# A change to a kernel

A Trainium2 kernel in raw Bass. Each change is traced through the code before it is run; then its result is given, and at the end why.

## The inputs

From the reference program:

~~~python
D_MODEL = 1024
BATCH = 1
SEQ = 256
DEPTH = 2
DEC_BATCH = 8
DEC_SEQ = 1
PAST_LEN = 2048
PAGE_SIZE = 128
N_GROUP_HEADS = 4
HEAD_DIM = 64
GROUP_W = N_GROUP_HEADS * HEAD_DIM
MIX_W = 4 * GROUP_W
CONV_K = 31
GLA_LR = 16
GLA_TAU = 16.0
GLA_CHUNK = 16
RET_CHUNK = 128
FOX_BLOCK = 128
D_FF = 2816
N_EXPERTS = 8
TOP_K = 2
D_EXPERT = 3584
EPS = 1e-6
IN_SPLITS = (GROUP_W, GROUP_W,
             GROUP_W, GROUP_W, GROUP_W, N_GROUP_HEADS,
             GROUP_W, GROUP_W, GROUP_W, GLA_LR, GROUP_W,
             GROUP_W, GROUP_W, GROUP_W, GROUP_W)
IN_COLS = 13 * GROUP_W + N_GROUP_HEADS + GLA_LR
kernel_name = 'hybrid_conv_fox_gla_retnet_adaln_decoder_step'
~~~

The reference program's inputs, by name, type and shape:

~~~text
x_prompt: float32 [1, 256, 1024]
x_sample: float32 [8, 1, 1024]
c_prompt: float32 [1, 1024]
c_sample: float32 [8, 1024]
state_conv: float32 [2, 8, 30, 256]
cache_k: float32 [160, 2, 128, 4, 64]
cache_v: float32 [160, 2, 128, 4, 64]
cache_logf: float32 [160, 2, 128, 4]
state_gla: float32 [2, 8, 4, 64, 64]
state_ret: float32 [2, 8, 4, 64, 64]
page_table: int32 [8, 16]
w_in: float32 [2, 1024, 3348]
w_out: float32 [2, 1024, 1024]
conv_w: float32 [2, 31, 256]
conv_b: float32 [2, 256]
conv_ln_g: float32 [2, 256]
conv_ln_b: float32 [2, 256]
fox_qn_g: float32 [2, 64]
fox_kn_g: float32 [2, 64]
fox_fb: float32 [2, 4]
gla_w_gate2: float32 [2, 16, 256]
gla_b_gate: float32 [2, 256]
gla_norm_g: float32 [2, 256]
ret_norm_g: float32 [2, 256]
norm1_g: float32 [2, 1024]
norm2_g: float32 [2, 1024]
w_ada: float32 [2, 1024, 6144]
b_ada: float32 [2, 6144]
ffn_w1: float32 [1, 1024, 2816]
ffn_w3: float32 [1, 1024, 2816]
ffn_w2: float32 [1, 2816, 1024]
moe_router: float32 [1, 1024, 8]
moe_w1: float32 [1, 8, 1024, 3584]
moe_w3: float32 [1, 8, 1024, 3584]
moe_w2: float32 [1, 8, 3584, 1024]
~~~

## The kernel

This version passes the check below. Parts that the changes do not touch are left out, as marked.

~~~python
from contextlib import ExitStack
import concourse.bass as bass
import numpy as np
from concourse import mybir
F32 = mybir.dt.float32
F32R = mybir.dt.float32r
I32 = mybir.dt.int32
U32 = mybir.dt.uint32
U8 = mybir.dt.uint8
ALU = mybir.AluOpType
ACT = mybir.ActivationFunctionType
AX = mybir.AxisListType
P = 128
DM = 1024
KC = DM // P
NP = 256
NS = 8
T = NP + NS
L = 2
NH, HD = 4, 64
GW = NH * HD
KW = 31
LR = 16
# ... lines 24 to 34 left out
NSLOT = 6
SHIFT = 4
NLOW = 4
COLS = 512
GRP = 32
NG = P // GRP
ZT = {'ca': 0, 'cg': 2, 'fq': 4, 'fk': 6, 'fv': 8, 'ff': 10, 'gq': 11, 'gk': 13, 'gv': 15,
      'glr': 17, 'go': 18, 'rq': 20, 'rk': 22, 'rv': 24, 'rg': 26}
NZ = 28
# ... lines 44 to 71 left out
STREAM = [(k, 0, i) for k in range(2) for i in range(2)]
# ... lines 73 to 82 left out
FB = [(j * COLS, min(COLS, DFF - j * COLS)) for j in range(-(-DFF // COLS))]
NFB = len(FB)
PW = PIECE // KC
FSTREAM = []
# ... lines 87 to 94 left out
PAIRS = [p for p in FSTREAM if p[0] == 'w1']
# ... lines 96 to 111 stand in the diff
         ('rms2', 'a')]
JPOS = {n: i for i, (n, _) in enumerate(JOBS)}
NJ = len(JOBS)
NBANK = 6
def job_no(l, name):
    return l * NJ + JPOS[name]
# ... lines 118 to 129 left out
for _l in range(L):
    ROWS_OF.append([('ada', _l, i) for i in range(ADA1, NADA)])
# ... lines 132 to 141 stand in the diff
    return [j] if j[0] == 'ada' else [('v', j[1], 2 * j[2]), ('v', j[1], 2 * j[2] + 1)]
# ... lines 143 to 153 stand in the diff
    return order
# ... lines 155 to 157 left out
def host_constants():
# ... lines 159 to 168 left out
    swap = np.zeros((P, P), f)
# ... lines 170 to 198 left out
def trunk_kernel(nc, xT, cT, vt, consts, conv_in, gla_in, ret_in, ptr, cache_k, cache_v, cache_logf,
# ... lines 200 to 202 left out
    with ctx:
# ... lines 204 to 208 left out
        def sbe(name, shape, dt=F32):
            return early.enter_context(nc.sbuf_tensor(name, shape, dt))
# ... lines 211 to 213 left out
        X = sb("X", [P, KC, T])
# ... lines 215 to 218 left out
        R = sb("R", [P, T])
        G2 = sb("G2", [LR, L, GW])
# ... lines 221 to 228 left out
        Z = sbe("Z", [P, NZ, T])
        ROWS = sbe("ROWS", [P, 2, COLS])
        PR = sbe("PR", [P, NH * P])
        UP = sbe("UP", [P, 2, KW - 1 + NP])
        UB = sbe("UB", [P, 2, NS, KW])
        TMK = sbe("TMK", [P, 2, GW])
# ... lines 235 to 240 stand in the diff
        RN = ST[:, 0:4 * T].rearrange("p (c t) -> p c t", c=4)
        SQ = RN
        def c_(name, rows=P, a=0, b=None):
            o, w = CCOL[name]
            return C[0:rows, o + a:o + (w if b is None else b)]
        def v_(l, name, i=0, n=1):
            return VT[:, l, VCOL[name] + i:VCOL[name] + i + n]
        ident, ones, heads = c_('ident'), c_('ones'), c_('heads')
        def slot(n):
            return ring_low[:, n, :] if n < NLOW else ring_high[:, n - NLOW, :]
        scr = slot(NSLOT)
# ... lines 252 to 255 left out
        PS = scr[:, 0:NH * 3 * P].rearrange("p (h c) -> p h c", h=NH)
        VE = scr[0:NS, 0:2048].rearrange("p (h b v) -> p h b v", h=NH, b=NS)
        WX = [scr[:, 512 * i:512 + 512 * i].rearrange("p (c t) -> p c t", c=2) for i in range(2)]
        EX = [scr[:, 1024 + 512 * i:1536 + 512 * i].rearrange("p (c t) -> p c t", c=2) for i in range(2)]
# ... lines 260 to 269 stand in the diff
        def halves(t, n):
            return t.rearrange("p c (b s i) -> p c b s i", s=2, i=1 << n)
        def block_sum(n):
            return halves(GSUM, n)[:, :, :, 0, (1 << n) - 1]
# ... lines 274 to 280 stand in the diff
        SR4 = SR[:, :, :].rearrange("p c (b v) -> p c b v", b=NS)
        early.close()
# ... lines 283 to 314 left out
        def small(a, n=1, rows=P):
            return SM[0:rows, a:a + n]
        EPSB = small(250)
# ... lines 318 to 333 left out
        z_ready = sem("z_ready")
        job_done = sem("job_done")
        job_read = {'a': sem("job_read_act"), 'v': sem("job_read_dve")}
        k_used = sem("k_used")
# ... lines 338 to 367 left out
        ev = {n: sem(n) for n in (
            "squares1", "h1", "q_squares", "q_sample", "fox_squares", "fox_qk", "fox_logf", "probs_max", "probs_exp", "probs",
            "row_terms", "past_totals", "max_part", "max_diag", "dec_shift", "dec_exp", "dec_sum", "dec_probs",
            "glu_gate", "glu", "conv_taps", "conv_y", "conv_sq", "conv_out", "gla_abs", "gla_ln", "gla_b", "gla_decays",
            "gla_q", "gla_kd", "gla_kexp", "gla_kq", "level_diff", "level_exp", "level_w", "ve_gla", "s_gla", "gla_sq",
            "gate_silu", "gla_cat", "rope", "ret_p", "ret_kd", "ve_ret", "s_ret", "ret_sq", "cat",
# ... lines 374 to 411 left out
            def add(self, ins):
                self.n += 1
                ins.then_inc(self.sem, 1)
            def wait(self):
                self.eng.wait_ge(self.sem, self.n)
# ... lines 417 to 424 left out
        def store(eng, dst, src):
            nstored[0] += 1
            eng.dma_start(dst, src).then_inc(stored, 16)
        @block.sync
        def _(sp):
# ... lines 430 to 469 left out
            def load_piece(e, q):
                kind, j, half = STREAM[q]
# ... lines 472 to 505 left out
        def _(pool):
            chain = Chain(pool, pool_chain)
            pool.dma_start(IDXI[:, :], ptr).then_inc(page_idx, 16)
            chain(nc.gpsimd.memset(UP[:, :, 0:KW - 1], 0.0))
            G = nc.gpsimd
            def glu(l):
                ca = Z[:, ZT['ca']:ZT['ca'] + 2, :]
# ... lines 513 to 522 stand in the diff
                t = O[:, :, 0:NP]
                for k in range(first, last):
# ... lines 525 to 528 left out
                if last == KW:
                    G.memset(small(249), 0.0).then_inc(ev["conv_taps"], 1)
# ... lines 531 to 537 stand in the diff
                        cache_logf.rearrange("n l (s t) h -> (n l s) (t h)", t=TPP),
                        bass.IndirectOffsetOnAxis(ap=IDX[:, l, b:b + 1], axis=0)).then_inc(logf_in, 16)
            for l in range(L):
                if l:
                    pool.wait_ge(ev["cat"], l)
                    pool.wait_ge(stored, 16 * STORES_PER_LAYER * l)
                    pool.wait_ge(ev["dense_out"], 1)
# ... lines 545 to 550 stand in the diff
                        u = (kind, l, b)
                        if (kind, b) == ('v', 0):
# ... lines 553 to 555 left out
                        nc.gpsimd.indirect_dma_start(
# ... lines 557 to 564 stand in the diff
        def _(pe):
            mm = nc.tensor.matmul
            emitted = {'job': 0, 'step': 0, 'closed': 0}
            def open_job(l, name):
                n = job_no(l, name)
                if n >= NBANK:
                    who, count = read_no(*divmod_job(n - NBANK))
                    pe.wait_ge(job_read[who], count)
                return psum[2 + n % NBANK]
            def close(ins):
                emitted['closed'] += 1
                ins.then_inc(job_done, 1)
            def one(l, name, lhsT, rhs, rows=P, at=0):
                b = open_job(l, name)
                n = rhs.free_size()
                close(mm(b[at:at + rows, 0:n], lhsT, rhs, start=True, stop=True))
            def norm_sum(l, name, src, squares):
                b = open_job(l, name)
                for c in range(KC):
                    pe.wait_ge(squares, l * KC + c + 1)
                    ins = mm(b[:, 0:T], ones, src[:, c, :], start=(c == 0), stop=(c == KC - 1))
                close(ins)
            def project(l, i, tiles=None):
                wait_unit(pe, ('in', l, i))
                n = sum(ZW[g] for g in ZUNITS[i])
                w = unit(('in', l, i))[:, 0:KC * n].rearrange("p (c n) -> p c n", n=n)
                for pos, (z, u, col, m) in enumerate(ZORDER):
                    if u != i or (tiles and z not in tiles):
                        continue
                    if l * NZ + pos >= 2:
                        pe.wait_ge(z_ready, l * NZ + pos - 1)
                    for c in range(KC):
                        if pos == 0:
                            pe.wait_ge(ev["h1"], l * KC + c + 1)
                        ins = mm(psum[pos % 2][0:m, 0:T], w[:, c, col:col + m], H[:, c, :],
                                 start=(c == 0), stop=(c == KC - 1))
                    ins.then_inc(z_done, 1)
            def turn(out, src, rows):
                return nc.tensor.transpose(out, src, ident[0:rows, 0:rows])
# ... lines 604 to 689 left out
            for l in range(L):
                def fill(place):
                    background(ROWS_OF[l], FILL[place][l])
# ... lines 693 to 702 left out
                fq = Z[:, ZT['fq']:ZT['fq'] + 2, :]
# ... lines 704 to 725 left out
                for i in range(4):
                    one(l, f'fn{i}', heads, SQ[:, i, :])
# ... lines 728 to 736 stand in the diff
                    b = open_job(l, f's{h}')
                    row = ident[0:NH, h:h + 1].to_broadcast([NH, P])
                    for at, qt, kt in ((0, 0, 0), (P, 1, 0), (2 * P, 1, 1)):
                        o = b[:, at:at + P]
                        mm(o, fq[s:s + HD, c, qt * P:(qt + 1) * P], fk[s:s + HD, c, kt * P:(kt + 1) * P],
                           start=True, stop=False)
# ... lines 743 to 749 stand in the diff
                    pe.wait_ge(ev["probs"], l * NH + h + 1)
# ... lines 751 to 757 left out
# ... lines 758 to 806 stand in the diff
                        b = open_job(l, f'{name}{s}')
# ... lines 808 to 813 left out
                pe.wait_ge(ev["gla_q"], l + 1)
# ... lines 815 to 837 left out
                for h in range(NH):
                    c, s = h // 2, (h % 2) * HD
                    for tt in range(2):
# ... lines 841 to 849 stand in the diff
                fill('gn')
# ... lines 851 to 862 stand in the diff
                    token_major(l, f'rkv{tt}', tt, (rk[:, 0, :], rk[:, 1, :], rv[:, 0, :], rv[:, 1, :]))
# ... lines 864 to 896 left out
                pe.wait_ge(ev["ret_sq"], l + 1)
# ... lines 898 to 912 left out
                if l % 2 == 0:
                    def dense_piece(q):
                        kind, j, i = FSTREAM[q]
# ... lines 916 to 1076 left out
        def _(act):
# ... lines 1078 to 1082 left out
            def rows(l, name):
                n = job_no(l, name)
                while True:
                    if turned[0] in turn_place and turned[0] < copied[0] and turn_place[turned[0]] <= n and (
                            copied[0] not in row_place or turn_place[turned[0]] <= row_place[copied[0]]):
                        use_rows(ROWJOBS[turned[0]])
                        turned[0] += 1
                    elif copied[0] in row_place and row_place[copied[0]] <= n:
                        copy_rows(ROWJOBS[copied[0]])
                        copied[0] += 1
                    else:
                        return
# ... lines 1095 to 1101 left out
            def use_rows(job):
                kind, l, i = job
                act.wait_ge(row_turned, RPOS[job] + 1)
                if kind == 'ada':
                    for q in range(4):
                        ins = A(MOD[:, l, 4 * i + q, :], psum[1][:, q * (NS + 1):(q + 1) * (NS + 1)], ACT.Identity,
                                bias=v_(l, 'b_ada', 4 * i + q))
# ... lines 1109 to 1114 left out
            def job(l, name):
                rows(l, name)
                act.wait_ge(job_done, job_no(l, name) + 1)
                return bank(l, name)
            def read(ins):
                ins.then_inc(job_read['a'], 1)
            def wait_read(l, name):
                act.wait_ge(job_read['a'], read_no(l, name)[1])
            def evacuate(l, i, tiles=None):
                for pos, (z, u, col, m) in enumerate(ZORDER):
                    if u == i and (not tiles or z in tiles):
                        act.wait_ge(z_done, l * NZ + pos + 1)
                        A(Z[0:m, z, :], psum[pos % 2][0:m, 0:T], ACT.Copy).then_inc(z_ready, 1)
            def log_sigmoid(x, e, ready, ready_n, exp_done, done):
                act.wait_ge(ready, ready_n)
                chain(A(e, e, ACT.Exp, scale=-1.0))
                A(e, e, ACT.Ln, bias=1.0).then_inc(done, 1)
# ... lines 1132 to 1134 left out
            for l in range(L):
                if l:
                    act.wait_ge(stored, 16 * nstored[0])
                if l:
                    for c in range(KC):
                        act.wait_ge(x_ready, c + 1)
                        A(H[:, c, :], X[:, c, :], ACT.Square).then_inc(ev["squares1"], 1)
                A(R[:, :], job(l, 'rms1')[:, 0:T], ACT.Sqrt, bias=EPSB, scale=1.0 / DM).then_inc(job_read['a'], 1)
# ... lines 1143 to 1155 left out
                A(LF[:, :], LF[:, :], ACT.Ln, bias=1.0).then_inc(ev_ffln, 1)
                act.wait_ge(z_ready, l * NZ + ZPOS[ZT['cg'] + 1] + 1)
                cg = Z[:, ZT['cg']:ZT['cg'] + 2, :]
                A(cg, cg, ACT.Sigmoid).then_inc(ev["glu_gate"], 1)
# ... lines 1160 to 1162 left out
                act.wait_ge(ev["fox_qk"], l + 1)
# ... lines 1164 to 1202 stand in the diff
                    if n == 1:
# ... lines 1204 to 1210 left out
                    A(e[:, :, :, 0, :], e[:, :, :, 0, :], ACT.Exp, scale=1.0 / 16.0).then_inc(ev["level_exp"], 1)
# ... lines 1212 to 1217 stand in the diff
                    c, s = h // 2, (h % 2) * HD
                    read(A(O[s:s + HD, c, 0:NP], job(l, f'gy{h}')[s:s + HD, 0:NP], ACT.Copy))
                for tt in range(2):
                    read(A(TMK[:, tt, :], job(l, f'gtk{tt}')[:, 0:GW], ACT.Copy))
# ... lines 1222 to 1228 stand in the diff
                    read(A(RNG[:, c, :], job(l, f'gn{c}')[:, 0:T], ACT.Sqrt, bias=EPSB, scale=1.0 / HD))
                for tt in range(2):
                    b = job(l, f'rkv{tt}')
# ... lines 1232 to 1237 stand in the diff
                    read(A(O[s:s + HD, c, 0:NP], job(l, f'ro{h}')[s:s + HD, 0:NP], ACT.Copy))
                read(A(PT[:, 0:P], job(l, 'rst')[:, 0:P], ACT.Copy))
                wait_read(l, 'rst')
# ... lines 1241 to 1253 left out
                for c in range(KC):
                    act.wait_ge(out_added, l * KC + c + 1)
                    A(Z[:, c, :], X[:, c, :], ACT.Square).then_inc(ev["squares2"], 1)
# ... lines 1257 to 1350 left out
        def _(dve):
            d = Chain(dve, dve_chain)
            V = nc.vector
            tt_, ts, stt = V.tensor_tensor, V.tensor_scalar, V.scalar_tensor_tensor
            def job(l, name):
                dve.wait_ge(job_done, job_no(l, name) + 1)
                return bank(l, name)
            def read(l, name, ins):
                ins.then_inc(job_read['v'], 1)
                dve.wait_ge(job_read['v'], read_no(l, name)[1])
            def wait_act_read(l, name):
                dve.wait_ge(job_read['a'], read_no(l, name)[1])
            def wait_z(l, g, i=None):
                dve.wait_ge(z_ready, l * NZ + ZPOS[ZT[g] + (max(ZW[g] // P - 1, 0) if i is None else i)] + 1)
            def signal(ins, name, count):
                ins.then_inc(ev[name], 1)
                dve.wait_ge(ev[name], count)
            def bmid(ap, n):
                return ap[:, None, :].to_broadcast([ap.shape[0], n, ap.shape[1]])
            def bend(ap, n):
                shape = list(ap.shape) + [n]
                return (ap[:, :, None] if len(ap.shape) == 2 else ap[:, :, :, None]).to_broadcast(shape)
# ... lines 1373 to 1394 left out
            def add_residual(l, dst, src, m, gate):
# ... lines 1396 to 1398 left out
                d.wait()
                return tt_(dst[:, NP:T], dst[:, NP:T], small(208, NS), ALU.add)
            def value_rows(v_off, signal_name, count):
                for h in range(NH):
                    v = KV8[:, v_off + h * HD:v_off + (h + 1) * HD]
                    ins = tt_(VE[:, h], bmid(v, NS), bend(ident[0:NS, 0:NS], HD), ALU.mult)
                    if h < NH - 1:
# ... lines 1406 to 1413 stand in the diff
                for c in range(2):
                    ins = stt(CAT[:, cat + c, :], O[:, c, :], v_(l, gain, c), Z[:, ZT[gate] + c, :],
                              ALU.mult, ALU.mult)
                    if c == 0:
                        d(ins)
                return ins
            V.memset(EPSB, EPS).then_inc(eps_ready, 1)
# ... lines 1421 to 1426 left out
            for l in range(L):
                if l == 0:
                    dve.wait_ge(more_consts_in, 16 * 4)
                    for c in range(KC):
                        tt_(H[:, c, :], X[:, c, :], X[:, c, :], ALU.mult).then_inc(ev["squares1"], 1)
# ... lines 1432 to 1435 left out
                def key_scores(b):
                    wait_act_read(l, f'qb{b // 2}')
                    wait_unit(dve, ('k', l, b))
                    k3 = unit(('k', l, b)).rearrange("p (t f) -> p t f", t=TPP)
                    d(tt_(k3, k3, bmid(QB[:, b, :], TPP), ALU.mult))
                    V.tensor_reduce(SC[:, b].rearrange("p h t -> p t h"),
                                    k3.rearrange("p t (h d) -> p t h d", h=NH), AX.X, ALU.add).then_inc(k_used, 1)
                wait_z(l, 'fq')
# ... lines 1444 to 1461 left out
                d.wait()
# ... lines 1463 to 1466 left out
                for i in range(2):
                    a, b = i * P, (i + 1) * P
# ... lines 1469 to 1477 stand in the diff
                for t in range(TPP - 2, -1, -1):
# ... lines 1479 to 1484 left out
                d(tt_(qk, fqk[:, 0:2, NP:T], fqk[:, 2:4, NP:T], ALU.mult))
# ... lines 1486 to 1502 stand in the diff
                sf = job(l, 'suf')[:, 0:32].rearrange("p (b h) -> p b h", b=NS)
                read(l, 'suf', tt_(PR4, PR4, bend(sf, TPP), ALU.add))
                mx = small(160, 32)
# ... lines 1506 to 1557 stand in the diff
                        ALU.subtract).then_inc(ev["level_diff"], 1)
                def weights(n):
                    e, w = halves(EX[n % 2], n), halves(WX[n % 2], n)
                    if n >= 2:
                        dve.wait_ge(job_done, job_no(l, f'lv{n - 2}1') + 1)
# ... lines 1563 to 1566 left out
                    d.wait()
# ... lines 1568 to 1575 left out
                for n in range(LEVELS):
                    difference(n)
                    if n == 1:
                        d.wait()
# ... lines 1580 to 1582 left out
                    weights(n)
# ... lines 1584 to 1589 stand in the diff
                dve.wait_ge(job_done, job_no(l, 'lv71') + 1)
                dve.wait_ge(ev["gla_decays"], l + 1)
                value_rows(GW, "ve_gla", l + 1)
# ... lines 1593 to 1608 stand in the diff
                    read(l, f'rr{i}', stt(t, job(l, f'rr{i}')[:, 0:T], sc, c_('sin'), ALU.mult, ALU.mult))
# ... lines 1610 to 1615 stand in the diff
                    d(tt_(RP(h)[:, 0:NP], b[:, 0:NP], dec[:, h, :], ALU.mult))
# ... lines 1617 to 1619 left out
                wait_act_read(l, 'rkv1')
# ... lines 1621 to 1627 left out
                dve.wait_ge(job_done, job_no(l, 'ro3') + 1)
# ... lines 1629 to 1643 left out
                for s in range(2):
# ... lines 1645 to 1651 stand in the diff
                        low_dense(q)
                dve.wait_ge(row_used, RPOS[('ada', l, NADA - 1)] + 1)
                for m in range(KC):
                    dve.wait_ge(out_done, l * KC + m + 1)
                    add_residual(l, X[:, m, :], psum[m % 2], m, 2).then_inc(out_added, 1)
                    dve.wait_ge(out_added, l * KC + m + 1)
                if l % 2 == 0:
                    norm(l, 'rms2', 'norm2', 4, 3, "h2")
                    added = 0
                    for q in range(NFP + 7):
# ... lines 1662 to 1682 left out
                        if 0 <= p < NFP and FSTREAM[p][0] == 'w2':
                            _, j, i = FSTREAM[p]
                            for m in range(4 * i, 4 * i + 4) if FB[j][1] == COLS else range(KC):
                                last = m % 4 == 3 if FB[j][1] == COLS else m == KC - 1
# ... lines 1687 to 1890 left out
~~~

## The check

Each version is built for the chip and then run in the instruction-level simulator with its race detector on. The run must end, and the outputs must be finite and agree with the reference within bounds. A version can fail by a data race, a semaphore race, a deadlock, NaN or inf, wrong values, a read of memory that it has not written, or a refusal by the build. The simulator fills memory that was never written with NaN and refuses most reads of bytes that still belong to an earlier tile.

## Change 1, to the kernel above

~~~diff
--- before.py
+++ after.py
@@ -96,16 +96,15 @@
 JOBS = [('rms1', 'a'), ('qn', 'a'), ('tqs', 'a')] + [(f'qb{i}', 'a') for i in range(4)]
 JOBS += [(f'fn{i}', 'a') for i in range(4)] + [('tkv0', 'a'), ('tkv1', 'a')]
 JOBS += [(f's{h}', 'v') for h in range(NH)]
+JOBS += [('snew', 'v'), ('suf', 'v'), ('gate0', 'v'), ('gate1', 'v'), ('mxt', 'v')]
 for _h in range(NH):
-    JOBS += [(f'pt{_h}', 'a'), (f'o{_h}', 'a')]
-JOBS += [('snew', 'v'), ('suf', 'v'), ('mxt', 'v'), ('mxb', 'v'), ('sumb', 'v')]
-JOBS += [('mean', 'v'), ('var', 'a')]
-JOBS += [('gate0', 'v'), ('gate1', 'v'), ('gtv0', 'a'), ('gtv1', 'a'), ('gts', 'a'), ('gd0', 'v'), ('gd1', 'v')]
+    JOBS += [(f'pt{_h}', 'a'), (f'o{_h}', 'a')] + ([('mxb', 'v')] if _h == 1 else [])
+JOBS += [('gtv0', 'a'), ('gtv1', 'a'), ('gts', 'a'), ('sumb', 'v'), ('gd0', 'v'), ('gd1', 'v')]
 JOBS += [(f'lv{_n}{_s}', 'v') for _n in range(LMASK) for _s in range(2)]
 JOBS += [('lv70', 'a'), ('lv71', 'a')] + [(f'gy{_h}', 'a') for _h in range(NH)] + [('gtk0', 'a'), ('gtk1', 'a'), ('gst', 'a')]
-JOBS += [('gx0', 'v'), ('gx1', 'v'), ('gs0', 'v'), ('gs1', 'v'),
-         ('gn0', 'a'), ('gn1', 'a')]
-JOBS += [(f'rr{i}', 'v') for i in range(4)] + [('rkv0', 'a'), ('rkv1', 'a'), ('rts', 'a')]
+JOBS += [('mean', 'v'), ('gx0', 'v'), ('gx1', 'v'), ('var', 'a')] + [(f'rr{i}', 'v') for i in range(4)]
+JOBS += [('gs0', 'v'), ('gs1', 'v'), ('gn0', 'a'), ('gn1', 'a')]
+JOBS += [('rkv0', 'a'), ('rkv1', 'a'), ('rts', 'a')]
 for _h in range(NH):
     JOBS += [(f'rs{_h}', 'v'), (f'ro{_h}', 'a')]
 JOBS += [('rst', 'a'), ('rx0', 'v'), ('rx1', 'v'), ('rd0', 'v'), ('rd1', 'v'), ('rn0', 'a'), ('rn1', 'a'),
@@ -132,10 +131,9 @@
     ROWS_OF[_l] += [('pv', _l, i) for i in range(NS // 2)]
     if _l + 1 < L:
         ROWS_OF[_l] += [('ada', _l + 1, i) for i in range(ADA1)]
-FILL = {'s': (16, 16), 'pt': (1, 1), 'snew': (4, 0), 'suf': (8, 1), 'mxt': (0, 6), 'mxb': (0, 0),
-        'sumb': (8, 0), 'mean': (8, 0), 'var': (0, 0), 'gate': (4, 0), 'lag': (14, 8), 'kq': (8, 8),
-        'gk': (8, 16), 'gx': (5, 8), 'gs': (4, 0), 'gn': (8, 9), 'rr': (0, 16),
-        'rope': (8, 12), 'rp': (2, 8), 'rst': (8, 8), 'rx': (8, 16), 'rd': (8, 0)}
+FILL = {'s': (16, 16), 'mxt': (8, 8), 'pt': (2, 2), 'mxb': (0, 0), 'sumb': (12, 8), 'lag': (10, 8), 'kq': (8, 8),
+        'gk': (8, 12), 'mean': (6, 6), 'gx': (6, 8), 'var': (4, 4), 'rr': (4, 8), 'gs': (6, 6), 'gn': (8, 9),
+        'rope': (8, 8), 'rp': (4, 8), 'rst': (8, 8), 'rx': (8, 12), 'rd': (8, 0)}
 ROWJOBS = ROWS_FIRST + sum(ROWS_OF, [])
 RPOS = {j: n for n, j in enumerate(ROWJOBS)}
 def row_units(j):
@@ -143,11 +141,9 @@
 def ring_units():
     order = list(ROWS_FIRST)
     for l in range(L):
-        order += [('in', l, 0), ('in', l, 1), ('in', l, 2)]
-        for b in range(NS):
-            order.append(('k', l, b))
-            if b < 5:
-                order.append(('in', l, 3 + b))
+        order += [('in', l, 0), ('in', l, 1), ('in', l, 2), ('k', l, 0), ('in', l, 3), ('k', l, 1), ('in', l, 4),
+                  ('k', l, 2), ('k', l, 3), ('in', l, 5), ('in', l, 6), ('k', l, 4), ('in', l, 7),
+                  ('k', l, 5), ('k', l, 6), ('k', l, 7)]
         for j in ROWS_OF[l]:
             order += row_units(j)
         order += [('out', l, 0), ('out', l, 1)]
@@ -235,6 +231,7 @@
         TMV = sbe("TMV", [P, 2, GW])
         PT = sbe("PT", [P, 3 * P])
         O = sbe("O", [P, 2, T])
+        KV8B = sbe("KV8B", [P, 2 * GW])
         ST = sbe("ST", [P, 4 * NS * HD])
         SG = ST[:, 0:2 * NS * HD].rearrange("p (c f) -> p c f", c=2)
         SR = ST[:, 2 * NS * HD:].rearrange("p (c f) -> p c f", c=2)
@@ -260,10 +257,9 @@
         ATT = scr[:, 2048:3072].rearrange("p (s t c i) -> p s t c i", s=2, t=2, c=2)
         ATT_OFF = scr[:, 3072:3584].rearrange("p (s c i) -> p s c i", s=2, c=2)
         TA = [scr[:, 512 * i:512 + 512 * i] for i in range(2)]
-        TA2 = scr[:, 1024:1024 + 2 * T].rearrange("p (c t) -> p c t", c=2)
-        GM = scr[:, 0:2 * T].rearrange("p (c t) -> p c t", c=2)
-        GA = scr[:, 2 * T:4 * T].rearrange("p (c t) -> p c t", c=2)
-        BCT, RNG = GM, GA
+        TA2 = Z[:, ZT['fq']:ZT['fq'] + 2, :]
+        GM, GA = (scr[:, 2048 + 2 * T * i:2048 + 2 * T * (i + 1)].rearrange("p (c t) -> p c t", c=2) for i in range(2))
+        BCT, RNG = (scr[:, 2 * T * i:2 * T * (i + 1)].rearrange("p (c t) -> p c t", c=2) for i in range(2))
         GX = Z[:, ZT['cg']:ZT['cg'] + 2, :]
         GKD = Z[:, ZT['fk']:ZT['fk'] + 2, 0:NP]
         GSUM = GX[:, :, 0:NP]
@@ -274,7 +270,7 @@
         PR4 = PR[:, :].rearrange("p (b h t) -> p b h t", b=NS, h=NH)
         CAT = H
         QS = PT[0:NS, 0:GW]
-        KV8 = Z[0:NS, ZT['ca']:ZT['ca'] + 2, :].rearrange("p c t -> p (c t)")[:, 0:2 * GW]
+        KV8 = KV8B[0:NS, :]
         FX = Z[0:NH, ZT['ff'], :]
         FS = TMK[0:NH].rearrange("p a b -> p (a b)")[:, 0:T]
         SG4 = SG[:, :, :].rearrange("p c (b v) -> p c b v", b=NS)
@@ -513,10 +509,9 @@
                 cg = Z[:, ZT['cg']:ZT['cg'] + 2, :]
                 pool.wait_ge(ev["glu_gate"], l + 1)
                 pool.wait_ge(states_in, 64 * (l + 1))
-                chain.add(G.tensor_tensor(UB[:, :, :, KW - 1], ca[:, :, NP:T], cg[:, :, NP:T], ALU.mult))
+                G.tensor_tensor(UB[:, :, :, KW - 1], ca[:, :, NP:T], cg[:, :, NP:T], ALU.mult).then_inc(ev["glu"], 1)
                 G.tensor_tensor(UP[:, :, KW - 1:], ca[:, :, 0:NP], cg[:, :, 0:NP], ALU.mult).then_inc(ev["glu"], 1)
-                chain.wait()
-                pool.wait_ge(ev["glu"], l + 1)
+                pool.wait_ge(ev["glu"], 2 * (l + 1))
             def taps(l, first, last):
                 y = Z[:, ZT['ca']:ZT['ca'] + 2, 0:NP]
                 cw = v_(l, 'conv_w', 0, 2 * KW).rearrange("p (c k) -> p c k", c=2)
@@ -531,7 +526,6 @@
                     pool.wait_ge(ev["conv_taps"], l + 1)
             pool.wait_ge(idx_ready, L)
             def gather_logf(l):
-                pool.wait_ge(ev["fox_qk"], l + 1)
                 for b in range(NS):
                     nc.gpsimd.indirect_dma_start(
                         scr[:, 3072 + b * TPP * NH:3072 + (b + 1) * TPP * NH], None,
@@ -545,6 +539,7 @@
                     chain(G.memset(UP[:, :, 0:KW - 1], 0.0))
                 for c in range(2):
                     pool.dma_start(UB[:, c, :, 0:KW - 1], conv_in[l, :, c]).then_inc(states_in, 16)
+                gather_logf(l)
                 for kind, cache in (('k', cache_k), ('v', cache_v)):
                     rows = cache.rearrange("n l (s t) h d -> (n l s) (t h d)", t=TPP)
                     for b in range(NS):
@@ -557,8 +552,8 @@
                             unit(u), None, rows,
                             bass.IndirectOffsetOnAxis(ap=IDX[:, l, b:b + 1], axis=0)
                         ).then_inc(unit_full(u)[0], 16)
-                        if (kind, b) == ('k', 2):
-                            gather_logf(l)
+                        if (kind, b) == ('k', NS - 1):
+                            pool.wait_ge(ev["fox_qk"], l + 1)
                             pool.dma_start(SG, gla_in[l]).then_inc(states_in, 16)
                             pool.dma_start(SR, ret_in[l]).then_inc(states_in, 16)
         @block.tensor
@@ -728,9 +723,8 @@
                 project(l, 2)
                 for tt in range(2):
                     token_major(l, f'tkv{tt}', tt, (fv[:, 0, :], fv[:, 1, :]))
-                for i in range(3, 8):
+                for i in range(3, 6):
                     project(l, i)
-                pe.wait_ge(z_ready, (l + 1) * NZ)
                 pe.wait_ge(ev["fox_logf"], l + 1)
                 for h in range(NH):
                     c, s = h // 2, (h % 2) * HD
@@ -743,7 +737,22 @@
                         mm(o, FS[:, qt * P:(qt + 1) * P], row, start=False, stop=False)
                         ins = mm(o, row, FX[:, kt * P:(kt + 1) * P], start=False, stop=True)
                     close(ins)
+                for i in range(6, 8):
+                    project(l, i)
+                pe.wait_ge(ev["row_terms"], l + 1)
+                one(l, 'snew', ones, small(64, 32))
+                pe.wait_ge(ev["past_totals"], l + 1)
+                b = open_job(l, 'suf')
+                mm(b[:, 0:32], c_('later'), small(96, 32), start=True, stop=False)
+                close(mm(b[:, 0:32], c_('ones', NH), small(128, 32, NH), start=False, stop=True))
+                for c in range(2):
+                    one(l, f'gate{c}', G2[:, l, c * P:(c + 1) * P], Z[0:LR, ZT['glr'], :])
+                pe.wait_ge(z_ready, (l + 1) * NZ)
                 fill('s')
+                pe.wait_ge(ev["max_part"], l + 1)
+                b = open_job(l, 'mxt')
+                close(turn(b[0:32, 0:P], small(160, 32), P))
+                fill('mxt')
                 for h in range(NH):
                     c, s = h // 2, (h % 2) * HD
                     fill('pt')
@@ -758,49 +767,22 @@
                     o = b[s:s + HD, :]
                     mm(o[:, 0:NP], TMV[:, 0, h * HD:(h + 1) * HD], PT[:, 0:NP], start=True, stop=False)
                     close(mm(o[:, P:NP], TMV[:, 1, h * HD:(h + 1) * HD], PT[:, NP:3 * P], start=False, stop=True))
-                fill('snew')
-                pe.wait_ge(ev["row_terms"], l + 1)
-                one(l, 'snew', ones, small(64, 32))
-                fill('suf')
-                pe.wait_ge(ev["past_totals"], l + 1)
-                b = open_job(l, 'suf')
-                mm(b[:, 0:32], c_('later'), small(96, 32), start=True, stop=False)
-                close(mm(b[:, 0:32], c_('ones', NH), small(128, 32, NH), start=False, stop=True))
-                fill('mxt')
-                pe.wait_ge(ev["max_part"], l + 1)
-                b = open_job(l, 'mxt')
-                close(turn(b[0:32, 0:P], small(160, 32), P))
-                fill('mxb')
-                pe.wait_ge(ev["max_diag"], l + 1)
-                one(l, 'mxb', c_('ones', 32), small(192, 32, 32))
-                fill('sumb')
-                pe.wait_ge(ev["dec_sum"], l + 1)
-                one(l, 'sumb', ones, small(64, 32))
-                cy = Z[:, ZT['ca']:ZT['ca'] + 2, :]
-                fill('mean')
-                pe.wait_ge(ev["conv_y"], l + 1)
-                b = open_job(l, 'mean')
-                for c in range(2):
-                    ins = mm(b[:, 0:T], ones, cy[:, c, :], start=(c == 0), stop=(c == 1))
-                close(ins)
-                fill('var')
-                pe.wait_ge(ev["conv_sq"], l + 1)
-                b = open_job(l, 'var')
-                for c in range(2):
-                    ins = mm(b[:, 0:T], ones, TA2[:, c, :], start=(c == 0), stop=(c == 1))
-                close(ins)
+                    if h == 1:
+                        fill('mxb')
+                        pe.wait_ge(ev["max_diag"], l + 1)
+                        one(l, 'mxb', c_('ones', 32), small(192, 32, 32))
                 gv = Z[:, ZT['gv']:ZT['gv'] + 2, :]
                 gq = Z[:, ZT['gq']:ZT['gq'] + 2, :]
                 gk = Z[:, ZT['gk']:ZT['gk'] + 2, :]
-                fill('gate')
-                for c in range(2):
-                    one(l, f'gate{c}', G2[:, l, c * P:(c + 1) * P], Z[0:LR, ZT['glr'], :])
                 for tt in range(2):
                     token_major(l, f'gtv{tt}', tt, (gv[:, 0, :], gv[:, 1, :]))
                 b = open_job(l, 'gts')
                 for n, src in enumerate((gk[:, 0, NP:T], gk[:, 1, NP:T], gv[:, 0, NP:T], gv[:, 1, NP:T])):
                     ins = turn(b[0:NS, n * P:(n + 1) * P], src, P)
                 close(ins)
+                fill('sumb')
+                pe.wait_ge(ev["dec_sum"], l + 1)
+                one(l, 'sumb', ones, small(64, 32))
                 def pair_products(name, keys, queries, tiles):
                     for s in range(2):
                         r = slice(s * HD, (s + 1) * HD)
@@ -841,9 +823,27 @@
                         ins = mm(b[s:s + HD, c * HD:(c + 1) * HD], TMK[:, tt, h * HD:(h + 1) * HD],
                                  TMV[:, tt, h * HD:(h + 1) * HD], start=(tt == 0), stop=(tt == 1))
                 close(ins)
+                cy = Z[:, ZT['ca']:ZT['ca'] + 2, :]
+                fill('mean')
+                pe.wait_ge(ev["conv_y"], l + 1)
+                b = open_job(l, 'mean')
+                for c in range(2):
+                    ins = mm(b[:, 0:T], ones, cy[:, c, :], start=(c == 0), stop=(c == 1))
+                close(ins)
                 fill('gx')
                 pe.wait_ge(ev["ve_gla"], l + 1)
                 sample_outer(l, ('gx0', 'gx1'), 0)
+                fill('var')
+                pe.wait_ge(ev["conv_sq"], l + 1)
+                b = open_job(l, 'var')
+                for c in range(2):
+                    ins = mm(b[:, 0:T], ones, TA2[:, c, :], start=(c == 0), stop=(c == 1))
+                close(ins)
+                rv = Z[:, ZT['rv']:ZT['rv'] + 2, :]
+                rq = Z[:, ZT['rq']:ZT['rq'] + 2, :]
+                rk = Z[:, ZT['rk']:ZT['rk'] + 2, :]
+                for i in range(4):
+                    one(l, f'rr{i}', c_('swap'), Z[:, ZT['rq'] + i, :])
                 fill('gs')
                 pe.wait_ge(ev["s_gla"], l + 1)
                 sample_read(l, ('gs0', 'gs1'), SG4, gq)
@@ -851,12 +851,6 @@
                 pe.wait_ge(ev["gla_sq"], l + 1)
                 for c in range(2):
                     one(l, f'gn{c}', heads, BCT[:, c, :])
-                rv = Z[:, ZT['rv']:ZT['rv'] + 2, :]
-                rq = Z[:, ZT['rq']:ZT['rq'] + 2, :]
-                rk = Z[:, ZT['rk']:ZT['rk'] + 2, :]
-                fill('rr')
-                for i in range(4):
-                    one(l, f'rr{i}', c_('swap'), Z[:, ZT['rq'] + i, :])
                 fill('rope')
                 pe.wait_ge(ev["rope"], l + 1)
                 for tt in range(2):
@@ -1164,39 +1158,32 @@
                 act.dma_start(k_out[l], Z[:, ZT['fk']:ZT['fk'] + 2, :]).then_inc(k_stored, 16)
                 act.wait_ge(z_ready, l * NZ + ZPOS[ZT['fv'] + 1] + 1)
                 store(act, v_out[l], Z[:, ZT['fv']:ZT['fv'] + 2, :])
-                for i in range(3, 8):
+                for i in range(3, 7):
                     evacuate(l, i)
                 act.wait_ge(ev["fox_logf"], l + 1)
                 store(act, logf_out[l], LF[:, :])
-                act.wait_ge(ev["glu"], l + 1)
-                for c in range(2):
-                    store(act, conv_out[l, :, c, 0:KW - 1], UP[:, c, NP:NP + KW - 1])
-                    store(act, conv_out[l, :, c, KW - 1:(NS + 1) * (KW - 1)].rearrange("p (b k) -> p b k", b=NS),
-                          UB[:, c, :, 1:KW])
-                rows(l, 'pt0')
                 for h in range(NH):
                     act.wait_ge(ev["probs_max"], l * NH + h + 1)
                     A(PS[:, h, 0:P], PS[:, h, 0:P], ACT.Exp, bias=small(2 * h), accum_out=small(8 + 2 * h)).then_inc(ev["probs_exp"], 1)
                     A(PS[:, h, P:3 * P], PS[:, h, P:3 * P], ACT.Exp, bias=small(2 * h + 1),
                       accum_out=small(9 + 2 * h)).then_inc(ev["probs_exp"], 1)
+                evacuate(l, 7)
+                act.wait_ge(ev["glu"], 2 * (l + 1))
+                for c in range(2):
+                    store(act, conv_out[l, :, c, 0:KW - 1], UP[:, c, NP:NP + KW - 1])
+                    store(act, conv_out[l, :, c, KW - 1:(NS + 1) * (KW - 1)].rearrange("p (b k) -> p b k", b=NS),
+                          UB[:, c, :, 1:KW])
+                act.wait_ge(ev["gla_abs"], l + 1)
+                chain(A(GA, GA, ACT.Exp, scale=-1.0))
+                A(GA, GA, ACT.Ln, bias=1.0).then_inc(ev["gla_ln"], 1)
                 for h in range(NH):
                     c, s = h // 2, (h % 2) * HD
                     read(A(PT[:, :], job(l, f'pt{h}')[:, 0:3 * P], ACT.Copy))
                     read(A(CAT[s:s + HD, 2 + c, 0:NP], job(l, f'o{h}')[s:s + HD, 0:NP], ACT.Copy))
-                rows(l, 'mxb')
-                act.wait_ge(ev["dec_shift"], l + 1)
-                chain.add(A(PR[:, :], PR[:, :], ACT.Exp))
-                A(small(32, 32), small(32, 32), ACT.Exp).then_inc(ev["dec_exp"], 1)
-                read(A(R[:, :], job(l, 'var')[:, 0:T], ACT.Sqrt, bias=EPSB, scale=1.0 / GW))
-                act.wait_ge(ev["conv_out"], l + 1)
-                A(CAT[:, 0:2, :], CAT[:, 0:2, :], ACT.Silu).then_inc(ev["gate_silu"], 1)
-                for g in ('go', 'rg'):
-                    z = Z[:, ZT[g]:ZT[g] + 2, :]
-                    A(z, z, ACT.Silu).then_inc(ev["gate_silu"], 1)
-                rows(l, 'gate1')
-                act.wait_ge(ev["gla_abs"], l + 1)
-                chain(A(GA, GA, ACT.Exp, scale=-1.0))
-                A(GA, GA, ACT.Ln, bias=1.0).then_inc(ev["gla_ln"], 1)
+                    if h == 2:
+                        act.wait_ge(ev["dec_shift"], l + 1)
+                        chain.add(A(PR[:, :], PR[:, :], ACT.Exp))
+                        A(small(32, 32), small(32, 32), ACT.Exp).then_inc(ev["dec_exp"], 1)
                 act.wait_ge(ev["gla_b"], l + 1)
                 A(GX[:, :, NP:T], GX[:, :, NP:T], ACT.Exp, scale=1.0 / 16.0).then_inc(ev["gla_decays"], 1)
                 for n in range(LEVELS):
@@ -1212,6 +1199,7 @@
                     A(e[:, :, :, 1, :], g[:, :, :, 1, :], ACT.Exp, scale=1.0 / 16.0).then_inc(ev["level_exp"], 1)
                 act.wait_ge(ev["gla_kd"], l + 1)
                 A(GKD, GKD, ACT.Exp, scale=1.0 / 16.0).then_inc(ev["gla_kexp"], 1)
+                act.wait_ge(ev["conv_taps"], l + 1)
                 for s in range(2):
                     read(A(ATT_OFF[:, s].rearrange("p c i -> p (c i)"), job(l, f'lv7{s}')[:, 0:NP], ACT.Copy))
                 for h in range(NH):
@@ -1222,7 +1210,10 @@
                 read(A(PT[:, P:2 * P], job(l, 'gst')[:, 0:P], ACT.Copy))
                 wait_read(l, 'gst')
                 store(act, gla_out[l, :, :, 0:HD], PT[:, P:2 * P].rearrange("p (c v) -> p c v", c=2))
-                rows(l, 'gx1')
+                for g in ('go', 'rg'):
+                    z = Z[:, ZT[g]:ZT[g] + 2, :]
+                    A(z, z, ACT.Silu).then_inc(ev["gate_silu"], 1)
+                read(A(R[:, :], job(l, 'var')[:, 0:T], ACT.Sqrt, bias=EPSB, scale=1.0 / GW))
                 act.wait_ge(ev["s_gla"], l + 1)
                 store(act, gla_out[l, :, :, HD:(NS + 1) * HD], SG[:, :, :])
                 for c in range(2):
@@ -1232,6 +1223,8 @@
                     chain.add(A(TMK[:, tt, :], b[:, 0:GW], ACT.Copy))
                     read(A(TMV[:, tt, :], b[:, GW:2 * GW], ACT.Copy))
                 read(A(KV8[:, :], job(l, 'rts')[0:NS, :], ACT.Copy))
+                act.wait_ge(ev["conv_out"], l + 1)
+                A(CAT[:, 0:2, :], CAT[:, 0:2, :], ACT.Silu).then_inc(ev["gate_silu"], 1)
                 act.wait_ge(ev["gla_cat"], l + 1)
                 for h in range(NH):
                     c, s = h // 2, (h % 2) * HD
@@ -1406,8 +1399,9 @@
                         d.add(ins)
                 d.wait()
                 signal(ins, signal_name, count)
-            def head_norm(l, squares, jobs, gain, gate, first, last, cat):
+            def head_squares(l, squares):
                 signal(tt_(BCT, O[:, :, :], O[:, :, :], ALU.mult), squares, l + 1)
+            def head_norm(l, jobs, gain, gate, cat):
                 wait_act_read(l, jobs[1])
                 d(V.reciprocal(RNG, RNG))
                 d(tt_(O[:, :, :], O[:, :, :], RNG, ALU.mult))
@@ -1469,9 +1463,8 @@
                     d(V.tensor_tensor_scan(FS[:, a:b], c_('ones', NH), LF[:, a:b],
                                            0.0 if i == 0 else FS[:, a - 1:a], ALU.mult, ALU.add))
                 signal(ts(FX[:, 0:NP], FS[:, 0:NP], -1.0, None, ALU.mult), "fox_logf", l + 1)
-                for b in range(2, NS):
+                for b in range(2, NS - 1):
                     key_scores(b)
-                dve.wait_ge(k_used, NS * (l + 1))
                 dve.wait_ge(logf_in, 16 * NS * (l + 1))
                 LT = LP.rearrange("p b t h -> p b h t")
                 d(V.memset(SUF[:, :, :, TPP - 1], 0.0))
@@ -1486,17 +1479,13 @@
                 rt = small(64, 32).rearrange("p (b c s) -> p b c s", b=NS, c=2)
                 d(tt_(rt[:, :, 0, :], bend(qk[:, 0, :], 2), bmid(c_('half'), NS), ALU.mult))
                 signal(tt_(rt[:, :, 1, :], bend(qk[:, 1, :], 2), bmid(c_('half'), NS), ALU.mult), "row_terms", l + 1)
+                key_scores(NS - 1)
+                dve.wait_ge(k_used, NS * (l + 1))
                 for h in range(NH):
                     read(l, f's{h}', tt_(PS[:, h, :], job(l, f's{h}')[:, 0:3 * P], c_('causal'), ALU.add))
                     d.add(V.tensor_reduce(small(2 * h), PS[:, h, 0:P], AX.X, ALU.max, negate=True))
                     V.tensor_reduce(small(2 * h + 1), PS[:, h, P:3 * P], AX.X, ALU.max,
                                     negate=True).then_inc(ev["probs_max"], 1)
-                for h in range(NH):
-                    dve.wait_ge(ev["probs_exp"], 2 * (NH * l + h + 1))
-                    d(V.reciprocal(small(8 + 2 * h, 2), small(8 + 2 * h, 2)))
-                    d.add(ts(PS[:, h, 0:P], PS[:, h, 0:P], small(8 + 2 * h), None, ALU.mult))
-                    ts(PS[:, h, P:3 * P], PS[:, h, P:3 * P], small(9 + 2 * h), None,
-                       ALU.mult).then_inc(ev["probs"], 1)
                 sn = small(32, 32)
                 d(tt_(PR4, SC, SUF, ALU.add))
                 read(l, 'snew', V.tensor_copy(sn, job(l, 'snew')[:, 0:32]))
@@ -1506,52 +1495,37 @@
                 pr3 = PR[:, :].rearrange("p (r t) -> p r t", t=TPP)
                 d(V.tensor_reduce(mx, pr3, AX.X, ALU.max))
                 signal(tt_(mx, mx, sn, ALU.max), "max_part", l + 1)
+                dve.wait_ge(ev["glu"], 2 * (l + 1))
+                for c in range(2):
+                    read(l, f'gate{c}', ts(GX[:, c, :], job(l, f'gate{c}')[:, 0:T], v_(l, 'b_gate', c), None, ALU.add))
+                d(ts(GM, GX, 0.0, None, ALU.min))
+                signal(stt(GA, GM, -2.0, GX, ALU.mult, ALU.add), "gla_abs", l + 1)
+                for h in range(NH):
+                    dve.wait_ge(ev["probs_exp"], 2 * (NH * l + h + 1))
+                    d(V.reciprocal(small(8 + 2 * h, 2), small(8 + 2 * h, 2)))
+                    d.add(ts(PS[:, h, 0:P], PS[:, h, 0:P], small(8 + 2 * h), None, ALU.mult))
+                    ts(PS[:, h, P:3 * P], PS[:, h, P:3 * P], small(9 + 2 * h), None,
+                       ALU.mult).then_inc(ev["probs"], 1)
                 read(l, 'mxt', V.tensor_reduce(small(240, 1, 32), job(l, 'mxt')[0:32, 0:P], AX.X, ALU.max))
                 signal(ts(small(192, 32, 32), ident[0:32, 0:32], small(240, 1, 32), None, ALU.mult), "max_diag", l + 1)
+                gq = Z[:, ZT['gq']:ZT['gq'] + 2, :]
+                gk = Z[:, ZT['gk']:ZT['gk'] + 2, :]
+                wait_z(l, 'gv')
+                signal(ts(gq, gq, HD ** -0.5, None, ALU.mult), "gla_q", l + 1)
                 mb = job(l, 'mxb')[:, 0:32]
                 d(tt_(sn, sn, mb, ALU.subtract))
                 read(l, 'mxb', tt_(pr3, pr3, bend(mb, TPP), ALU.subtract))
                 signal(V.memset(small(241), 0.0), "dec_shift", l + 1)
+                dve.wait_ge(ev["gla_ln"], l + 1)
+                signal(tt_(GX, GM, GA, ALU.subtract), "gla_b", l + 1)
                 dve.wait_ge(ev["dec_exp"], l + 1)
                 signal(V.tensor_reduce(small(64, 32), pr3, AX.X, ALU.add), "dec_sum", l + 1)
                 read(l, 'sumb', tt_(small(160, 32), job(l, 'sumb')[:, 0:32], sn, ALU.add))
                 d(V.reciprocal(small(160, 32), small(160, 32)))
                 d(tt_(sn, sn, small(160, 32), ALU.mult))
                 signal(tt_(pr3, pr3, bend(small(160, 32), TPP), ALU.mult), "dec_probs", l + 1)
-                ca = Z[:, ZT['ca']:ZT['ca'] + 2, :]
-                dve.wait_ge(job_done, job_no(l, 'o3') + 1)
-                cw = v_(l, 'conv_w', 0, 2 * KW).rearrange("p (c k) -> p c k", c=2)
-                UBW = TA[0][:, 0:2 * NS * KW].rearrange("p (c b k) -> p c b k", c=2, b=NS)
-                dve.wait_ge(ev["conv_taps"], l + 1)
-                for c in range(2):
-                    d.add(tt_(UBW[:, c], UB[:, c], bmid(cw[:, c, :], NS), ALU.mult))
-                d.wait()
-                for c in range(2):
-                    d.add(V.tensor_reduce(ca[:, c, NP:T], UBW[:, c], AX.X, ALU.add))
-                d.wait()
-                signal(tt_(ca, ca, bend(v_(l, 'conv_b', 0, 2), T), ALU.add), "conv_y", l + 1)
-                b = job(l, 'mean')[:, 0:T]
-                read(l, 'mean', ts(R[:, :], b, -1.0 / GW, None, ALU.mult))
-                d(tt_(ca, ca, bmid(R[:, :], 2), ALU.add))
-                signal(tt_(TA2, ca, ca, ALU.mult), "conv_sq", l + 1)
-                wait_act_read(l, 'var')
-                d(V.reciprocal(R[:, :], R[:, :]))
-                d(tt_(ca, ca, bmid(R[:, :], 2), ALU.mult))
-                for c in range(2):
-                    d.add(ts(CAT[:, c, :], ca[:, c, :], v_(l, 'ln_g', c), v_(l, 'ln_b', c), ALU.mult, ALU.add))
-                d.wait()
-                signal(V.memset(small(241), 0.0), "conv_out", l + 1)
-                for c in range(2):
-                    read(l, f'gate{c}', ts(GX[:, c, :], job(l, f'gate{c}')[:, 0:T], v_(l, 'b_gate', c), None, ALU.add))
-                d(ts(GM, GX, 0.0, None, ALU.min))
-                signal(stt(GA, GM, -2.0, GX, ALU.mult, ALU.add), "gla_abs", l + 1)
-                dve.wait_ge(ev["gla_ln"], l + 1)
-                signal(tt_(GX, GM, GA, ALU.subtract), "gla_b", l + 1)
-                gq = Z[:, ZT['gq']:ZT['gq'] + 2, :]
-                gk = Z[:, ZT['gk']:ZT['gk'] + 2, :]
-                wait_z(l, 'gv')
-                signal(ts(gq, gq, HD ** -0.5, None, ALU.mult), "gla_q", l + 1)
                 d.add(V.memset(ATT.rearrange("p s t c i -> p (s t c i)"), 0.0))
+                dve.wait_ge(job_done, job_no(l, 'pt3') + 1)
                 def difference(n):
                     g = halves(GSUM, n)
                     tt_(halves(EX[n % 2], n)[:, :, :, 0, :], bend(block_sum(n), 1 << n), g[:, :, :, 0, :],
@@ -1584,6 +1558,17 @@
                 dve.wait_ge(k_stored, 16 * (l + 1))
                 signal(tt_(GKD, bend(GSUM[:, :, NP - 1], NP), GSUM, ALU.subtract), "gla_kd", l + 1)
                 keep_pairs(f'lv{LMASK - 1}', LMASK - 1)
+                ca = Z[:, ZT['ca']:ZT['ca'] + 2, :]
+                cw = v_(l, 'conv_w', 0, 2 * KW).rearrange("p (c k) -> p c k", c=2)
+                UBW = TA[0][:, 0:2 * NS * KW].rearrange("p (c b k) -> p c b k", c=2, b=NS)
+                dve.wait_ge(ev["conv_taps"], l + 1)
+                for c in range(2):
+                    d.add(tt_(UBW[:, c], UB[:, c], bmid(cw[:, c, :], NS), ALU.mult))
+                d.wait()
+                for c in range(2):
+                    d.add(V.tensor_reduce(ca[:, c, NP:T], UBW[:, c], AX.X, ALU.add))
+                d.wait()
+                signal(tt_(ca, ca, bend(v_(l, 'conv_b', 0, 2), T), ALU.add), "conv_y", l + 1)
                 dve.wait_ge(ev["gla_kexp"], l + 1)
                 signal(tt_(GKD, GKD, gk[:, :, 0:NP], ALU.mult), "gla_kq", l + 1)
                 wait_act_read(l, 'gts')
@@ -1593,16 +1578,13 @@
                 for c in range(2):
                     d.add(tt_(SG4[:, c], SG4[:, c], bend(GX[:, c, NP:T], HD), ALU.mult))
                 d.wait()
+                b = job(l, 'mean')[:, 0:T]
+                read(l, 'mean', ts(R[:, :], b, -1.0 / GW, None, ALU.mult))
+                d(tt_(ca, ca, bmid(R[:, :], 2), ALU.add))
+                signal(tt_(TA2, ca, ca, ALU.mult), "conv_sq", l + 1)
                 for c in range(2):
                     read(l, f'gx{c}', tt_(SG[:, c, :], SG[:, c, :], job(l, f'gx{c}')[:, :], ALU.add))
                 signal(V.memset(small(241), 0.0), "s_gla", l + 1)
-                for s in range(2):
-                    r = slice(s * HD, (s + 1) * HD)
-                    b = job(l, f'gs{s}')[r, 0:2 * NS].rearrange("p (c b) -> p c b", c=2)
-                    read(l, f'gs{s}', V.tensor_copy(O[r, :, NP:T], b))
-                dve.wait_ge(ev["gate_silu"], 3 * (l + 1))
-                wait_act_read(l, 'gy3')
-                signal(head_norm(l, "gla_sq", ('gn0', 'gn1'), 'gla_g', 'go', None, None, 4), "gla_cat", l + 1)
                 for i in range(4):
                     z, t = Z[:, ZT['rq'] + i, :], TA[i % 2][:, 0:T]
                     sc = 1.0 if i < 2 else HD ** -0.5
@@ -1610,6 +1592,21 @@
                     d(stt(z, z, sc, c_('cos'), ALU.mult, ALU.mult))
                     d(tt_(z, z, t, ALU.add))
                 signal(V.memset(small(241), 0.0), "rope", l + 1)
+                for s in range(2):
+                    r = slice(s * HD, (s + 1) * HD)
+                    b = job(l, f'gs{s}')[r, 0:2 * NS].rearrange("p (c b) -> p c b", c=2)
+                    read(l, f'gs{s}', V.tensor_copy(O[r, :, NP:T], b))
+                dve.wait_ge(ev["gate_silu"], 3 * l + 2)
+                wait_act_read(l, 'gy3')
+                head_squares(l, "gla_sq")
+                wait_act_read(l, 'var')
+                d(V.reciprocal(R[:, :], R[:, :]))
+                d(tt_(ca, ca, bmid(R[:, :], 2), ALU.mult))
+                for c in range(2):
+                    d.add(ts(CAT[:, c, :], ca[:, c, :], v_(l, 'ln_g', c), v_(l, 'ln_b', c), ALU.mult, ALU.add))
+                d.wait()
+                signal(V.memset(small(241), 0.0), "conv_out", l + 1)
+                signal(head_norm(l, ('gn0', 'gn1'), 'gla_g', 'go', 4), "gla_cat", l + 1)
                 dec = c_('decay').rearrange("p (h t) -> p h t", h=NH)
                 for h in range(NH):
                     b = job(l, f'rs{h}')
@@ -1645,7 +1642,9 @@
                     r = slice(s * HD, (s + 1) * HD)
                     d(tt_(CAT[r, 2:4, NP:T], sn4[r, :, s, :], fv[r, :, NP:T], ALU.mult))
                     d(tt_(CAT[r, 2:4, NP:T], CAT[r, 2:4, NP:T], pv4[r, :, s, :], ALU.add))
-                signal(head_norm(l, "ret_sq", ('rn0', 'rn1'), 'ret_g', 'rg', None, None, 6), "cat", l + 1)
+                head_squares(l, "ret_sq")
+                dve.wait_ge(ev["gate_silu"], 3 * (l + 1))
+                signal(head_norm(l, ('rn0', 'rn1'), 'ret_g', 'rg', 6), "cat", l + 1)
                 dve.wait_ge(stored, 16 * STORES_PER_LAYER * (l + 1))
                 if l == 0:
                     for q in range(NSPLIT):
~~~

### Trace

1. The diff, hunk by hunk.
 - JOBS: snew, suf, gate0, gate1, mxt now precede pt0. mxb follows o1, sumb follows gts, mean follows gst, var follows gx1, and rr precedes gs.
 - FILL: new background step counts, with new places.
 - ring_units: explicit k/in order.
 - Buffers: new KV8B. TA2 moves to Z fq, GM/GA to scr 2048:3104, and BCT/RNG stay at scr 0:1056. KV8 leaves Z ca.
 - Pool: glu counts two per layer. gather_logf comes first, and the fox_qk wait moves to the SG/SR loads.
 - PE, ACT, DVE: the same work reordered. head_squares is split from head_norm.

2. Does each engine follow JOBS? Take a layer base of 0: s0..s3 are 13..16, snew 17, suf 18, gate0 19, gate1 20, mxt 21, pt0/o0/pt1/o1 22..25, mxb 26, pt2..o3 27..30, gtv0/gtv1 31/32, gts 33, sumb 34, gd0/gd1 35/36. PE emits in that order. Then come gst, mean, gx0, gx1, var, rr0..rr3, gs0, gs1, gn0, gn1, rkv0, and PE matches. DVE reads s, snew, suf, gates, mxt, mxb, sumb, then later mean, gx, rr, gs. ACT reads pt/o pairs, then later lv7, gy, gtk, gst, var, gn, rkv. Both match their subsequences, so the counts from `read_no` hold.

3. Do the six banks block? gate0 (19) needs s0 (13) read. mxb (26) needs gate1 (20), and pt2 (27) needs mxt (21). gs1 (mean+9) needs var (mean+3), which ACT reads before its `s_gla` wait. Its input conv_sq is signalled by DVE before the gx reads. No circle here.

4. Projection against softmax. ACT evacuates units 3..6, then waits `probs_max` four times before `evacuate(l, 7)`. PE `project(7)` issues its two tiles; PE then stalls on z_ready at `(l + 1) * NZ`, after the gates. DVE needs s0..s3, already closed before project 6, the `logf_in` gathers, and the key scores up to `key_scores(NS - 1)`. Ring positions: in5 is 9 and needs k0 (3); k7 is 15 and needs in5 (9), used before the fox_logf wait; in7 is 12 and needs in4 (6). All are free in time.

5. Is Z glr ready for the gate matmuls, issued before `pe.wait_ge(z_ready, (l + 1) * NZ)`? Position 27 waits z_ready for `l*NZ + 26`, covering positions 0..25. Only a glr in position 26 or 27 would be open. ZORDER is left out, so this stays unproved, with no printed evidence against it.

6. Pool. After k7 it waits fox_qk and issues SG and SR. states_in reaches 32 + 32 = 64 per layer, which is what glu waits for. UB and UP each increment glu, and every printed waiter asks for `2 * (l + 1)`, the full total, so no partial count is accepted. DVE waits on it before writing GX over cg, so both glu reads of cg are closed.

7. Early logf writes scr 3072:3584 before fox_qk. At layer 1 it follows the `cat`, `stored` and `dense_out` waits, so ATT_OFF of layer 0 is dead. Lines 252 to 255 are left out; PS ends at 1536. GA occupies 2576:3104 and overlaps LP's first 32 columns. GA is written after PR4 consumed SUF, and SUF's computation from LP comes earlier on DVE with waits in the printed parts.

8. PS at scr 0:1536 against WX/EX. The removed o3 wait is replaced by `job_no(l, 'pt3') + 1` before the first difference; o reads PT, not PS, so pt3 suffices. ATT is cleared at 2048:3072 before it, but GM/GA were consumed by the waited gla_b.

9. UBW now comes after the levels: 2*8*31 = 496 columns in WX[0]. Level 6 is its last user, and keep_pairs for lv6 waits for those jobs; level 7 uses 512:1024. VE (0:2048) waits lv71. The rr scratch at 0:264 and 512:776 follows both gx reads, so PE has finished with VE. BCT and RNG follow rope.

10. TA2 in Z fq: score matmuls and the qk product are long complete. KV8B: gts is written at level 1 before value_rows, which sits behind `wait_act_read(l, 'gts')`. rts overwrites it only after s_gla. Rows 0:8 are written in full before reading. O: Pool's tap scratch is protected from the gy copies by ACT's new `conv_taps` wait; the DVE gs copies wait on later jobs.

11. gate_silu. ACT issues go and rg, then CAT. DVE waits `3 * l + 2` before gla_cat and `3 * (l + 1)` before cat. ACT increments in one stream, so the partial count means exactly go and rg. CAT's Silu follows conv_out, and DVE signals conv_out before gla_cat. It also follows rkv and rts, which need rope and, behind the gn jobs, gla_sq, both signalled before conv_out.

12. Removed `rows(...)` calls. While PE is in fill('s'), ACT may be waiting for gla_abs. DVE needs snew, suf and the gates, all closed before that fill, then ACT reaches job pt0 and serves rows. At `h == 2`, dec_shift needs mxb, closed before pt2. The sharp place is fill('sumb'): ACT after o3 waits gla_b and then level_diff, which DVE sends only after sumb. If PE needs a row copied whose place is later than o3, the circle closes. If an ada row takes eight steps, layer 0 enters at 16+8+8 = 32 and ends at 44, crossing one row end at 40. Whether the second row start needs the first copied depends on left-out lines 604 to 689.

13. Does the passing code bear on that? By the same assumed step size, its lag fill of 14 goes from 52 to 66, past 56 and 64, possibly while ACT is in the level loop. That suggests slack or a hidden rows call but does not prove it. Layer 1 ends the sumb fill at 40, exactly on a boundary.

14. Space. KV8B adds 2 KiB per partition to the early group; the total cannot be formed.

15. Weighing. Every printed alias and count closes. The riskiest new access is the DVE write of GX over cg, closed by `dve.wait_ge(ev["glu"], 2 * (l + 1))`. What remains open is the sumb fill (a hang) and glr's position (a race), both in left-out lines. The forecast is a pass, with the hang as the main alternative.

Verdict before the run: it passes the check (chance of passing: 66 in 100).

### Result

The version deadlocked.

~~~text
DeadlockException: Deadlock detected!
simulate(): machine quiescent with 24 timeline(s) still parked — deadlock:
  core 0 I-1734: parked on SemWait { wait: SyncWait { sync_type: semaphore, id: 125, ant_name: Some("row_copied"), wait_mode: sem_ge_imm, wait_value: Some(9), wait_reg: None }, receive_overhead_ns: 12 }
  core 0 I-6529: parked on SemWait { wait: SyncWait { sync_type: semaphore, id: 226, ant_name: Some("level_diff"), wait_mode: sem_ge_imm, wait_value: Some(1), wait_reg: None }, receive_overhead_ns: 8 }
  core 0 I-8131: parked on SemWait { wait: SyncWait { sync_type: semaphore, id: 130, ant_name: Some("job_done"), wait_mode: sem_ge_imm, wait_value: Some(35), wait_reg: None }, receive_overhead_ns: 7 }
[cut]
~~~

## Trying a fix

Step 12 found this circle in `fill('sumb')`: I-1734 waits for `row_copied` 9, I-6529 for `level_diff` 1, I-8131 for `job_done` 35, the close of sumb (34). The message is cut there. ACT has to serve rows up to sumb between o3 and the level loop.

~~~diff
--- before.py
+++ after.py
@@ -1185,4 +1185,5 @@
                         chain.add(A(PR[:, :], PR[:, :], ACT.Exp))
                         A(small(32, 32), small(32, 32), ACT.Exp).then_inc(ev["dec_exp"], 1)
+                rows(l, 'sumb')
                 act.wait_ge(ev["gla_b"], l + 1)
                 A(GX[:, :, NP:T], GX[:, :, NP:T], ACT.Exp, scale=1.0 / 16.0).then_inc(ev["gla_decays"], 1)
~~~

The call lets ACT copy and use every row placed up to sumb before it waits on DVE, so PE can leave the fill. The exponentials behind `dec_sum` are issued earlier, at `h == 2`, so the call closes no new circle with them. It adds no store and no space. A later `lag` fill may meet the same gap in left-out lines, and a race may hide behind the hang. A pass is the likelier outcome. Chance of passing: 70 in 100.

The patched version passed the check.

The run confirms that serving rows up to `sumb` ends the hang; the patched version was not run on a chip. The added call cures the fault. It makes ACT wait for rows placed up to `sumb` before `gla_b`, which gives up some of ACT's freedom to run ahead of PE there. The feared second gap in the `lag` fill, which rested on left-out lines, did not stop this run, and no other printed place needs mending.

## Why change 1 failed

The rule comes from the code: each engine runs its stream in order, so a fill that needs a row copied needs ACT to reach a `rows` or `job` call before ACT waits on anything that lies behind that fill.

Before the change, ACT had `rows(l, 'mxb')`, `job(l, 'var')` and `rows(l, 'gate1')` ahead of the level loop. `job` serves rows before it waits, and `var` came after `sumb` in JOBS. The streams as ordered leave the three waits unmet on a chip too, so it would hang (not run).

The trace in hindsight. Step 12 found the exact circle, and step 13 then set it aside with "That suggests slack or a hidden rows call". It leaned on the passing code's lag fill, while admitting that this proved nothing. The nearer comparison was printed: the kernel before the change served rows in `job(l, 'var')` and `rows(l, 'gate1')`, after its sumb fill's place and before ACT first depended on the levels. The failing version has no `rows` or `job` call between `o3` and `gla_b`, while it raises layer 0's sumb fill from 8 to 12 steps.

The sums in step 12 hold: 16 + 8 + 8 = 32, ending at 44. The eight steps per row stay an assumption. Step 15 ranked below a pass a circle whose DVE side, and the lack of a service call on ACT between `o3` and `gla_b`, stood in printed lines. PE's wait inside the fill and ACT's wait for `level_diff` are in left-out lines; the message shows both.

The other open point, `glr` in step 5, is unchanged in the patched version, whose run with the race detector on reported nothing.

To carry over. When jobs or fills are reordered and calls such as `rows(l, ...)` that serve another engine are removed, list for each non-empty fill the last service call ahead of the serving engine's first wait on anything that lies behind that fill. Check that its job number reaches that fill's place.
